# A change to a kernel

A Trainium2 kernel in Tile for eight cores. Each change is traced through the code before it is run; then its result is given, and at the end why.

## The inputs

From the reference program:

~~~python
D_MODEL = 1024
BATCH = 1
SEQ = 512
DEPTH = 1
POOL_WIDTH = D_MODEL // 2
POOL_WINDOWS = (2, 4, 8, 16)
N_POOL_GROUPS = len(POOL_WINDOWS)
POOL_GROUP = POOL_WIDTH // N_POOL_GROUPS
HEAD_DIM = 64
N_HEADS = (D_MODEL // 2) // HEAD_DIM
N_KV = 2
HEADS_PER_KV = N_HEADS // N_KV
Q_WIDTH = N_HEADS * HEAD_DIM
KV_WIDTH = N_KV * HEAD_DIM
CMP_STRIDE = 16
CMP_BLOCK = 2 * CMP_STRIDE
CMP_HIDDEN = 4 * HEAD_DIM
SLC_BLOCK = 64
N_SELECT = 16
WINDOW = 512
Q_BLOCK = SLC_BLOCK
ALIBI_MAX = 8.0
MIX_SIZES = (POOL_WIDTH, Q_WIDTH, KV_WIDTH, KV_WIDTH, KV_WIDTH, KV_WIDTH, KV_WIDTH, KV_WIDTH, 3 * N_HEADS, 2 * D_MODEL)
MIX_IN = sum(MIX_SIZES)
V_SLOTS = (3, 5, 7)
D_FF = 2816
ALPHA = (2.0 * DEPTH) ** 0.25
BETA = (8.0 * DEPTH) ** -0.25
LN_EPS = 1e-5
NEG = -1e30
FORCE = 1e9
kernel_name = 'hybrid_pool_nsa_macaron_block'
~~~

The reference program's inputs, by name, type and shape, before any split over the cores:

~~~text
x: bfloat16 [1, 512, 1024]
c: bfloat16 [1, 1024]
ln_in_g: bfloat16 [1024]
ln_in_b: bfloat16 [1024]
w_ada: bfloat16 [1, 1024, 9216]
b_ada: bfloat16 [1, 9216]
ffn1_w_in: bfloat16 [1, 1024, 5632]
ffn1_w_out: bfloat16 [1, 2816, 1024]
ln1_g: bfloat16 [1, 1024]
ln1_b: bfloat16 [1, 1024]
w_mix_in: bfloat16 [1, 1024, 3864]
pool_w: bfloat16 [1, 4, 128, 128]
pool_scale: bfloat16 [1, 512]
cmp_pos_k: bfloat16 [1, 32, 64]
cmp_k_w1: bfloat16 [1, 2048, 256]
cmp_k_w2: bfloat16 [1, 256, 64]
cmp_pos_v: bfloat16 [1, 32, 64]
cmp_v_w1: bfloat16 [1, 2048, 256]
cmp_v_w2: bfloat16 [1, 256, 64]
w_branch_a: bfloat16 [1, 512, 1024]
w_branch_b: bfloat16 [1, 512, 1024]
w_mix_out: bfloat16 [1, 1024, 1024]
ln2_g: bfloat16 [1, 1024]
ln2_b: bfloat16 [1, 1024]
ffn2_w_in: bfloat16 [1, 1024, 5632]
ffn2_w_out: bfloat16 [1, 2816, 1024]
ln3_g: bfloat16 [1, 1024]
ln3_b: bfloat16 [1, 1024]
~~~

## The kernel

This version passes the check below.

~~~python
import contextlib
import numpy as np
import ml_dtypes
import concourse.bass as bass
import concourse.tile as tile
from concourse import mybir
BF = mybir.dt.bfloat16
F32 = mybir.dt.float32
ACTF = mybir.ActivationFunctionType
ALU = mybir.AluOpType
AX = mybir.AxisListType
D = 1024
FF = 352
ALPHA = 2.0 ** 0.25
EPS = 1e-5
NEG = -1e30
WINDOWS = (2, 4, 8, 16)
NB = 31
def input_shard_spec():
    return {}
def _tables():
    bf = ml_dtypes.bfloat16
    p = np.arange(128)
    ident = np.eye(128, dtype=np.float32)
    dmask = np.where(p[None, :] <= p[:, None], 0.0, NEG)
    cmask = np.zeros((128, 4, 32), np.float32)
    for t in range(4):
        for n in range(32):
            cmask[:, t, n] = np.where(t * 128 + p >= 16 * n + 31, 0.0, NEG)
    c1 = np.concatenate([ident, dmask, cmask.reshape(128, 128)], 1).astype(bf)
    m4 = np.where((p[:, None] % 32) == (p[None, :] % 32), 1.0 / 1024, 0.0)
    valid = (p >= 31).astype(np.float32)[:, None]
    c2 = np.concatenate([m4, valid, np.full((128, 1), -0.5), np.zeros((128, 1)), np.full((128, 1), EPS)], 1).astype(np.float32)
    band = np.zeros((8, 128, 3, 128), np.float32)
    tt = p[None, :]
    ss = p[:, None]
    for c in range(8):
        w = WINDOWS[c // 2]
        cnt0 = np.minimum(tt + 1, w)
        inwin = (ss <= tt) & (ss > tt - w)
        band[c, :, 0] = np.where(inwin, 1.0 / cnt0, 0.0) - np.eye(128)
        band[c, :, 1] = np.where(inwin, 1.0 / w, 0.0) - np.eye(128)
        band[c, :, 2] = np.where(ss - 128 > tt - w, 1.0 / w, 0.0)
    band = band.reshape(8, 128, 384).astype(bf)
    ka = np.zeros((8, 2, 544), np.float32)
    pos = np.concatenate([np.arange(512), 16 * np.arange(32) + 31])
    for h in range(8):
        sl = 2.0 ** (-(h + 1))
        ka[h, 0] = sl * 64 * (pos // 64)
        ka[h, 1] = sl * (pos % 64)
    return c1, c2, band, ka.astype(bf)
def kernel(tc, ins, outs):
    nc = tc.nc
    pid = nc.partition_id()
    gq = pid // 4
    jj = pid % 4
    g4 = gq * 4
    kvoff = jj * 128 + 1024 + (jj // 3) * 128 + gq * 64
    c1, c2, band_np, ka_np = _tables()
    t_c1 = nc.inline_tensor(c1, name="tc1")
    t_c2 = nc.inline_tensor(c2, name="tc2")
    t_band = nc.inline_tensor(band_np, name="tband")
    t_ka = nc.inline_tensor(ka_np, name="tka")
    with contextlib.ExitStack() as es:
        es.enter_context(nc.allow_non_contiguous_dma(reason="narrow weight slices"))
        es.enter_context(nc.allow_low_precision("bf16 activations"))
        W = es.enter_context(tc.sbuf_pool(name="W", bufs=1))
        X = es.enter_context(tc.sbuf_pool(name="X", bufs=1))
        Bp = es.enter_context(tc.sbuf_pool(name="Bp", bufs=2))
        PM = es.enter_context(tc.psum_pool(name="PM", bufs=6))
        PSU = es.enter_context(tc.psum_pool(name="PSU", bufs=2))
        def ps_mm(shape, dt=F32):
            return PM.tile(shape, dt, name="mm", tag="mm")
        def ps_su(shape, dt=F32):
            return PSU.tile(shape, dt, name="su", tag="su")
        def ps_sm(shape, dt=F32):
            return PM.tile(shape, dt, name="sm", tag="mm")
        sp = nc.sync.dma_start
        aq = nc.scalar.dma_start
        vr1 = W.tile([16, 128], BF, name="vr1")
        vr3 = W.tile([6, 128], BF, name="vr3")
        vrc = W.tile([8, 128], BF, name="vrc")
        vrb = W.tile([3, 128], BF, name="vrb")
        vr2 = W.tile([68, 128], BF, name="vr2")
        def rows(ap, n):
            return ap.rearrange("(a b) -> a b", b=128)
        xin = [X.tile([128, 256], BF, name=f"xin{h}") for h in range(2)]
        xv = ins["x"][0].rearrange("(h s i) (q f) -> h s q i f", h=2, s=8, q=4)
        cc1 = W.tile([128, 384], BF, name="cc1")
        cc2 = W.tile([128, 132], F32, name="cc2")
        bada = ins["b_ada"][0].rearrange("(a b) -> a b", b=128)
        wav = ins["w_ada"][0].rearrange("(kt p) n -> p kt n", p=128)
        wa1 = W.tile([128, 8, 384], BF, name="wa1")
        warm = W.tile([128, 1], F32, name="warm")
        nc.vector.memset(warm[:], 0.0)
        nc.scalar.activation(warm[:], warm[:], ACTF.Tanh)
        sp(out=vrc[:], in_=rows(ins["c"][0], 8))
        aq(out=cc1[:], in_=t_c1[:, :])
        for k in range(0, 8, 2):
            sp(out=wa1[:, k:k + 2, :], in_=wav[:, k:k + 2, bass.ds(pid * 384, 384)])
        aq(out=xin[0][:], in_=xv[0, bass.ds(pid, 1)].rearrange("s q i f -> (s q) i f"))
        aq(out=cc2[:], in_=t_c2[:, :])
        aq(out=vrb[:], in_=bada[bass.ds(pid * 3, 3), :])
        sp(out=xin[1][:], in_=xv[1, bass.ds(pid, 1)].rearrange("s q i f -> (s q) i f"))
        gq_ = nc.gpsimd.dma_start
        gq_(out=vr1[0:8, :], in_=rows(ins["ln_in_g"], 8))
        gq_(out=vr1[8:16, :], in_=rows(ins["ln_in_b"], 8))
        hist = []
        def dep(d, prev):
            tc.add_manual_dep(d.ins, prev.ins.name,
                              mybir.DependencyInfo(mybir.DependencyClass.Sync, mybir.DependencyReason.DATA),
                              reason="pace weight loads")
        def ld(out, in_, cost=0.75, budget=2.3, after=None):
            d = sp(out=out, in_=in_)
            tot = cost
            for prev, pc in reversed(hist):
                tot += pc
                if tot > budget:
                    dep(d, prev)
                    break
            if after is not None:
                dep(d, after)
            hist.append((d, cost))
        def load_ffn(nm, budget, after=None):
            wi = W.tile([128, 8, 2, FF], BF, name=nm + "i")
            v = ins[nm + "_w_in"][0].rearrange("(kt p) (g n) -> p kt g n", p=128, g=2)
            for k in range(8):
                ld(wi[:, k], v[:, k, :, bass.ds(pid * FF, FF)], 0.55, budget, after=after if k == 0 else None)
            wo = W.tile([128, 3, 1024], BF, name=nm + "o")
            vo = ins[nm + "_w_out"][0]
            for k in range(3):
                n = 128 if k < 2 else 96
                ld(wo[:n, k, :], vo[bass.ds(pid * FF + k * 128, n), :], 0.75, budget)
            return wi, wo
        f1i, f1o = load_ffn("ffn1", 2.8)
        ld(vr3[:], bada[bass.ds(pid * 6 + 24, 6), :], 0.05)
        lnr = {}
        def load_lnrow(nm, key):
            t = W.tile([128, 256], BF, name="lr" + key)
            v = ins[nm] if len(ins[nm].shape) == 1 else ins[nm][0]
            ld(t[:], v.rearrange("(q f) -> q f", f=256).unsqueeze(1).to_broadcast([4, 32, 256]), 0.2)
            lnr[key] = t
        load_lnrow("ln_in_g", "g0")
        load_lnrow("ln_in_b", "b0")
        wz = ins["w_mix_in"][0].rearrange("(kt p) n -> p kt n", p=128)
        small = iter([(vr2[i * 8:i * 8 + 8, :], rows(ins[nm][0], 8))
                      for i, nm in enumerate(("ln1_g", "ln1_b", "ln2_g", "ln2_b"))]
                     + [(vr2[32:36, :], rows(ins["pool_scale"][0], 4)),
                        (vr2[36:52, :], ins["cmp_pos_k"][0].rearrange("(a t) d -> a (t d)", t=2)),
                        (vr2[52:68, :], ins["cmp_pos_v"][0].rearrange("(a t) d -> a (t d)", t=2))])
        wa2 = W.tile([128, 8, 768], BF, name="wa2")
        for k in range(0, 8, 2):
            ld(wa2[:, k:k + 2, :], wav[:, k:k + 2, bass.ds(pid * 768 + 3072, 768)], 1.2, 4.8)
            ld(*next(small), 0.05, 6)
        wkq = W.tile([128, 8, 128], BF, name="wkq")
        wtk = W.tile([128, 8, 196], BF, name="wtk")
        ld(wkq[:, :, 0:64], wz[:, :, bass.ds(kvoff, 64)], 0.75, 5)
        ld(wkq[:, :, 64:128], wz[:, :, bass.ds(pid * 64 + 512, 64)], 0.75, 5)
        ld(*next(small), 0.05, 6)
        ld(wtk[:, :, 0:64], wz[:, :, bass.ds(gq * 64 + 1408, 64)], 0.75, 5)
        ld(wtk[:, :, 64:128], wz[:, :, bass.ds(gq * 64 + 1664, 64)], 0.75, 5)
        ld(*next(small), 0.05, 6)
        ld(*next(small), 0.05, 6)
        pw = W.tile([128, 4, 128], BF, name="pw")
        wA = W.tile([128, 4, 128], BF, name="wA")
        w1 = W.tile([128, 2, 16, 32], BF, name="w1")
        w2 = W.tile([64, 8, 64], BF, name="w2")
        wgab = W.tile([128, 8, 256], BF, name="wgab")
        kaug = W.tile([66, 2, 512], BF, name="kaug")
        kcaug = W.tile([66, 32], BF, name="kcaug")
        band = W.tile([128, 384], BF, name="band")
        wab = W.tile([128, 8, 128], BF, name="wab")
        wmo = W.tile([128, 1024], BF, name="wmo")
        def loads_mix(first):
            ld(wtk[:, :, 128:131], wz[:, :, bass.ds(pid * 3 + 1792, 3)], 0.45, 5, after=first)
            ld(wtk[:, :, 131:195], wz[:, :, bass.ds(pid * 64, 64)], 0.75, 5)
            load_lnrow("ln1_g", "g1")
            load_lnrow("ln1_b", "b1")
            ld(pw[:], ins["pool_w"][0].rearrange("g c d -> c g d"), 0.75, 5)
            ld(wA[:], ins["w_branch_a"][0].rearrange("(g p) n -> p g n", p=128)[:, :, bass.ds(pid * 128, 128)], 0.75, 5)
            for ty, nm in enumerate(("k", "v")):
                ld(w1[:, ty], ins[f"cmp_{nm}_w1"][0].rearrange("(m p) n -> p m n", p=128)[:, :, bass.ds(pid * 32, 32)],
                   0.9, 4)
            for ab in range(2):
                for k in range(0, 8, 4):
                    ld(wgab[:, k:k + 4, ab * 128:(ab + 1) * 128],
                       wz[:, k:k + 4, bass.ds(pid * 128 + 1816 + 1024 * ab, 128)], 0.75, 3)
            for br in range(2):
                ld(kaug[64:66, br, :], t_ka[bass.ds(pid, 1), :, 0:512].rearrange("r p f -> p (r f)"), 0.05)
            ld(kcaug[64:66, :], t_ka[bass.ds(pid, 1), :, 512:544].rearrange("r p f -> p (r f)"), 0.05)
            for ty, nm in enumerate(("k", "v")):
                ld(w2[ty * 32:ty * 32 + 32], ins[f"cmp_{nm}_w2"][0].rearrange("(r p) n -> p r n", p=32), 0.2)
        def loads_out(first):
            ld(wmo[:], ins["w_mix_out"][0, bass.ds(pid * 128, 128), :], after=first)
            ld(band[:], t_band[bass.ds(pid, 1), :, :].rearrange("r p f -> p (r f)"), 0.3)
            ld(wab[64:128], ins["w_branch_b"][0].rearrange("(r p) n -> p r n", p=64)[:, :, bass.ds(pid * 128, 128)])
        ident = cc1[:, 0:128]
        dmask = cc1[:, 128:256]
        cmask = cc1[:, 256:384].rearrange("p (t n) -> p t n", t=4)
        m4 = cc2[:, 0:128]
        valid = cc2[:, 128:129]
        mhalf = cc2[:, 129:130]
        zeps = cc2[:, 130:132]
        def mk(nm, shape, dt=BF):
            return [X.tile(shape, dt, name=f"{nm}{h}") for h in range(2)]
        modA = X.tile([128, 8, 3], F32, name="modA")
        modB = X.tile([128, 8, 6], F32, name="modB")
        hall = {s: mk("hall%d" % s, [128, 8, 8, 32]) for s in range(2)}
        hall[2] = hall[0]
        recv = {s: mk("recv%d" % s, [128, 8, 256]) for s in range(2)}
        kvall = mk("kvall", [64, 8, 256])
        glall = mk("glall", [64, 8, 2, 16])
        adall = mk("adall", [128, 8, 256])
        rmix = mk("rmix", [128, 8, 256])
        oall = recv[0]
        shared = [modA[:], modB[:]]
        for l in (hall[0], hall[1], *recv.values(), kvall, glall, adall, rmix):
            shared += [t[:] for t in l]
        cc = es.enter_context(tc.collective(replica_groups=[list(range(8))], shared_outs=shared, sems=24))
        es.enter_context(tc.manual_schedule())
        sem_it = iter(cc.sems)
        def xchg(dst, src, **kw):
            s = next(sem_it)
            inc = cc.remote_dma_broadcast_einops(dst, src, remote_sem=s, **kw)
            cc.wait_inc(s, inc, acquire=[dst])
        def run(g):
            for _ in g:
                pass
        def weave(main, side, at):
            for i, _ in enumerate(main):
                for _ in range(at.count(i)):
                    next(side, None)
            run(side)
        def keep_warm(n):
            ps = ps_mm([128, 384])
            for _ in range(n):
                nc.tensor.matmul(ps[:], ident, cc1[:], start=True, stop=True)
        def cols_of(vr, n, nm):
            ps = ps_sm([128, 128], BF)
            nc.tensor.transpose(ps[:, :n], vr[:n, :], ident[:n, :n])
            cb = W.tile([128, n], BF, name=nm + "b")
            nc.vector.tensor_copy(cb[:], ps[:, :n])
            cf = W.tile([128, n], F32, name=nm + "f")
            nc.vector.tensor_copy(cf[:], cb[:])
            return cb, cf
        def ada(wt, n, bias, dst):
            ps = ps_sm([128, n])
            for i in range(n):
                for k in range(8):
                    mm = nc.tensor.matmul(ps[:, i:i + 1], wt[:, k, i * 128:(i + 1) * 128], cact[:, k:k + 1],
                                          start=(k == 0), stop=(k == 7))
            mine = W.tile([128, n], F32, name=f"adam{n}")
            nc.vector.scalar_tensor_tensor(mine[:], ps[:], 0.5, bias, ALU.mult, ALU.add)
            xchg(dst[:], mine[:], repeat="R p f -> S p R f")
            return mm
        def ab_cols(nm, g, b, scale, shift, eng):
            one = W.tile([128, 8], F32, name=nm + "1")
            eng.tensor_scalar(one[:], scale, 1.0, None, ALU.add)
            A = W.tile([128, 8], F32, name=nm + "A")
            eng.tensor_tensor(A[:], one[:], g, ALU.mult)
            Bc = W.tile([128, 8], F32, name=nm + "B")
            eng.tensor_tensor(Bc[:], one[:], b, ALU.mult)
            eng.tensor_tensor(Bc[:], Bc[:], shift, ALU.add)
            return A, Bc
        def ab_rows(rows_, nm, *args):
            vxs = []
            for v in ab_cols("m" + nm, *args):
                vx = Bp.tile([128, 8, 32], BF, name="vxr")
                nc.gpsimd.tensor_copy(vx[:], v[:].unsqueeze(2).to_broadcast([128, 8, 32]))
                vxs.append(vx)
            yield
            for x, vx in zip("AB", vxs):
                ps = ps_sm([128, 256])
                for q in range(4):
                    for j in range(2):
                        nc.tensor.matmul(ps[q * 32:q * 32 + 32, j * 128:(j + 1) * 128], vx[:, 2 * q + j, :], ident,
                                         start=True, stop=True)
                r = W.tile([128, 256], BF, name=f"row{nm}{x}")
                nc.scalar.copy(r[:], ps[:])
                rows_.append(r)
            yield
        def fold_gate(col, mul, wts):
            vx = Bp.tile([128, 8, 128], BF, name="vxf")
            nc.gpsimd.tensor_copy(vx[:], col.unsqueeze(2).to_broadcast([128, 8, 128]))
            yield
            r = Bp.tile([128, 1024], BF, name="grow")
            for dh in range(2):
                ps = ps_mm([128, 512])
                for k in range(4):
                    nc.tensor.matmul(ps[:, k * 128:(k + 1) * 128], vx[:, dh * 4 + k, :], ident, start=True, stop=True)
                nc.scalar.mul(r[:, dh * 512:(dh + 1) * 512], ps[:], mul)
            yield
            for n, w in wts:
                nc.gpsimd.tensor_tensor(w, w, r[:n], ALU.mult)
                yield
        def ln_stats(y, st):
            s1 = Bp.tile([128, 1], F32, name="s1")
            s2 = Bp.tile([128, 1], F32, name="s2")
            junk = Bp.tile([128, 256], BF, name="junk")
            nc.scalar.activation(junk[:], y, ACTF.Square, accum_out=s2[:])
            nc.vector.reduce_sum(s1[:], y, AX.X)
            yield
            ps = ps_sm([128, 2])
            nc.tensor.matmul(ps[:, 0:1], m4, s1[:], start=True, stop=True)
            nc.tensor.matmul(ps[:, 1:2], m4, s2[:], start=True, stop=True)
            ms = Bp.tile([128, 2], F32, name="ms")
            nc.vector.tensor_tensor(ms[:], ps[:], zeps, ALU.add)
            ve = Bp.tile([128, 1], F32, name="ve")
            nc.vector.scalar_tensor_tensor(ve[:], ms[:, 0:1], ms[:, 0:1], ms[:, 1:2], ALU.mult, ALU.subtract,
                                           reverse1=True)
            rstd = Bp.tile([128, 1], F32, name="rstd")
            nc.gpsimd.tensor_tensor(out=rstd[:], in0=ve[:], in1=mhalf, op=ALU.pow)
            st += [ms[:, 0:1], rstd[:]]
        def alpha_rows(key):
            for v in "gb":
                a = lnr["a" + v + "0"] if key == "2" else W.tile([128, 256], F32, name="la" + v + key)
                nc.gpsimd.tensor_scalar(a[:], lnr[v + key][:], ALPHA, None, ALU.mult)
                lnr["a" + v + key] = a
        def affine(out, y, st, g, b, nm):
            t = Bp.tile([128, 256], F32, name=nm)
            nc.vector.scalar_tensor_tensor(t[:], y, st[0], g, ALU.subtract, ALU.mult)
            nc.vector.scalar_tensor_tensor(out, t[:], st[1], b, ALU.mult, ALU.add)
        def ln_phase(y, dst, key, axl, h, AB=None):
            st = []
            yield from ln_stats(y, st)
            xh = Bp.tile([128, 256], BF, name="xh")
            if AB is None:
                nc.vector.tensor_scalar(xh[:], y, st[0], st[1], ALU.subtract, ALU.mult)
            else:
                affine(xh[:], y, st, AB[0][:], AB[1][:], "axt")
            yield
            pt = ps_sm([128, 2, 128], BF)
            for j in range(2):
                nc.tensor.transpose(pt[:, j, :], xh[:, j * 128:(j + 1) * 128], ident)
            hT = Bp.tile([128, 8, 32], BF, name="hT")
            nc.vector.tensor_copy(hT[:].rearrange("p (q j) i -> p j q i", j=2),
                                  pt[:].rearrange("p j (q i) -> p j q i", q=4))
            xchg(dst[:], hT[:], repeat="R p k i -> S p k R i")
            yield
            ax = X.tile([128, 256], BF, name=f"ax{key}{h}")
            affine(ax[:], y, st, lnr["ag" + key][:], lnr["ab" + key][:], "axt")
            axl[h] = ax
        def modulate(hin, A, Bc):
            hm = hin
            for k in range(8):
                if k in (3, 5, 7):
                    nc.scalar.activation(hm[:, k], hin[:, k], ACTF.Identity, bias=Bc[:, k:k + 1], scale=A[:, k:k + 1])
                else:
                    nc.vector.tensor_scalar(hm[:, k], hin[:, k], A[:, k:k + 1], Bc[:, k:k + 1], ALU.mult, ALU.add)
            return hm
        def sum9(r, ax):
            ps = ps_su([128, 256])
            nc.tensor.matmul(ps[:], ident, ax[:], start=True, stop=False)
            for i in range(8):
                nc.tensor.matmul(ps[:], ident, r[:, i, :], start=False, stop=(i == 7))
            return ps
        evac_n = [0]
        def evac(out, in_):
            evac_n[0] += 1
            if evac_n[0] % 2:
                nc.scalar.copy(out, in_)
            else:
                nc.vector.tensor_copy(out, in_)
        def act_ev(out, in_):
            nc.scalar.copy(out, in_)
        def dve_ev(out, in_):
            nc.vector.tensor_copy(out, in_)
        def ffn(hin, A, Bc, wi, wo, dst, ev=None):
            ev = ev or (act_ev, dve_ev, act_ev, dve_ev, act_ev)
            hm = modulate(hin, A, Bc) if A is not None else hin
            yield
            gT = Bp.tile([128, 3, 256], BF, name="gT")
            for m in range(3):
                M = 128 if m < 2 else 96
                ps = ps_mm([128, 2, 256])
                for gu in range(2):
                    for k in range(8):
                        nc.tensor.matmul(ps[:M, gu, :], wi[:, k, gu, m * 128:m * 128 + M],
                                         hm[:, k].rearrange("p r (t i) -> p t r i", t=2),
                                         start=(k == 0), stop=(k == 7))
                    yield
                th = Bp.tile([128, 256], F32, name="th")
                nc.scalar.activation(th[:M], ps[:M, 0, :], ACTF.Tanh, scale=0.5)
                nc.vector.scalar_tensor_tensor(th[:M], th[:M], 1.0, ps[:M, 0, :], ALU.add, ALU.mult)
                nc.vector.tensor_tensor(gT[:M, m, :], th[:M], ps[:M, 1, :], ALU.mult)
                yield
            snd = Bp.tile([128, 4, 2, 256], BF, name="snd")
            blk = [(0, 0, 512), (1, 0, 512), (2, 0, 512), (3, 0, 256), (3, 256, 256)]
            pso = [ps_mm([128, n]) for _, _, n in blk]
            def part(ps, o, c0, n, ks):
                t, dh = o // 2, o % 2
                for k in ks:
                    K = 128 if k < 2 else 96
                    nc.tensor.matmul(ps[:], gT[:K, k, t * 128:t * 128 + 128],
                                     wo[:K, k, dh * 512 + c0:dh * 512 + c0 + n], start=(k == 0), stop=(k == 2))
            for i, (ps, b) in enumerate(zip(pso, blk)):
                part(ps, *b, (0, 1))
                if i in (1, 4):
                    yield
            for i, (ps, (o, c0, n)) in enumerate(zip(pso, blk)):
                part(ps, o, c0, n, (2,))
                t, q0 = o // 2, (o % 2) * 2 + c0 // 256
                ev[i](snd[:, q0:q0 + n // 256, t, :], ps[:].rearrange("p (q f) -> p q f", f=256))
                if i in (1, 2):
                    yield
            xchg(dst[:], snd[:].rearrange("p q t f -> p (q t) f"), rearrange="R (S k) t f -> S (t k) R f")
            yield
        def ln_after(r, axl, h, dst, key, AB):
            ps = sum9(r, axl[h])
            yield from ln_phase(ps[:], dst, key, axl, h, AB)
        qaug = W.tile([66, 512], BF, name="qaug")
        nc.gpsimd.memset(qaug[64:66, :], 1.0)
        vpad = W.tile([128, 4, 2, 128], BF, name="vpad")
        nc.gpsimd.memset(vpad[:, :, :, 0:64], 0.0)
        upad = W.tile([128, 4, 128], BF, name="upad")
        nc.gpsimd.memset(upad[:, :, 64:128], 0.0)
        vcpad = W.tile([32, 128], BF, name="vcpad")
        nc.gpsimd.memset(vcpad[:, 0:64], 0.0)
        glg = W.tile([64, 8, 32], BF, name="glg")
        ax = [None, None]
        AB1, AB2 = [], []
        _, cf = cols_of(vrc, 8, "vc")
        cth = W.tile([128, 8], F32, name="cth")
        nc.scalar.activation(cth[:], cf[:], ACTF.Tanh, scale=0.5)
        cact = W.tile([128, 8], BF, name="cact")
        nc.vector.scalar_tensor_tensor(cact[:], cth[:], 1.0, cf[:], ALU.add, ALU.mult)
        s0a = ln_phase(xin[0][:], hall[0][0], "0", ax, 0)
        s0b = ln_phase(xin[1][:], hall[0][1], "0", ax, 1)
        next(s0a)
        next(s0a)
        _, bf_ = cols_of(vrb, 3, "vb")
        ada(wa1, 3, bf_[:], modA)
        next(s0a)
        next(s0b)
        v1b, v1f = cols_of(vr1, 16, "v1")
        mA = modA[:].rearrange("p r f -> p (r f)")
        mB = modB[:].rearrange("p r f -> p (r f)")
        A0, B0 = ab_cols("m0", v1f[:, 0:8], v1f[:, 8:16], mA[:, 8:16], mA[:, 0:8], nc.vector)
        keep_warm(9)
        def mixprep():
            pt = ps_mm([128, 4, 128], BF)
            As = Bp.tile([128, 4, 128], BF, name="As", bufs=1)
            for g in range(4):
                nc.tensor.transpose(pt[:, g, :], pw[:, g, :], ident)
                nc.gpsimd.tensor_scalar(As[:, g, :], wA[:, g, :], v2f[:, 32 + g:33 + g], None, ALU.mult)
            pwT = Bp.tile([128, 4, 128], BF, name="pwT", bufs=1)
            nc.scalar.copy(pwT[:], pt[:])
            yield
            pe = ps_mm([128, 4, 128])
            for g in range(4):
                nc.tensor.matmul(pe[:, g, :], pwT[:, g, :], As[:, g, :], start=True, stop=True)
            wv = wab[0:64].rearrange("p (g two) n -> p g two n", two=2)
            nc.scalar.copy(wv[:, :, 0, :], pe[0:64])
            nc.scalar.copy(wv[:, :, 1, :], pe[64:128])
            yield
        fg1 = fold_gate(mA[:, 16:24], 0.25, [(128, f1o[:, 0, :]), (128, f1o[:, 1, :]), (96, f1o[:96, 2, :])])
        f1a = ffn(hall[0][0], A0, B0, f1i, f1o, recv[0][0])
        f1b = ffn(hall[0][1], A0, B0, f1i, f1o, recv[0][1])
        fg2 = fold_gate(mB[:, 16:24], 0.5, [(128, wmo[:])])
        def steps(g, n):
            for _ in range(n):
                next(g)
        next(f1a)
        next(fg1)
        next(f1a)
        next(s0b)
        next(fg1)
        next(f1a)
        next(s0b)
        run(fg1)
        alpha_rows("0")
        steps(f1a, 9)
        next(f1b)
        run(f1a)
        run(s0a)
        l1a = ln_after(recv[0][0], ax, 0, hall[1][0], "1", AB1)
        l1b = ln_after(recv[0][1], ax, 1, hall[1][1], "1", AB1)
        steps(f1b, 1)
        _, v3f = cols_of(vr3, 6, "v3")
        run(s0b)
        steps(f1b, 2)
        loads_mix(ada(wa2, 6, v3f[:], modB))
        steps(f1b, 1)
        v2b, v2f = cols_of(vr2, 68, "v2")
        next(l1a)
        r1 = ab_rows(AB1, "1", v2f[:, 0:8], v2f[:, 8:16], mB[:, 8:16], mB[:, 0:8], nc.gpsimd)
        next(r1)
        steps(f1b, 2)
        run(r1)
        next(l1a)
        steps(f1b, 2)
        next(l1a)
        mp = mixprep()
        next(mp)
        r2 = ab_rows(AB2, "2", v2f[:, 16:24], v2f[:, 24:32], mB[:, 32:40], mB[:, 24:32], nc.gpsimd)
        next(r2)
        next(fg2)
        alpha_rows("1")
        steps(f1b, 2)
        run(f1b)
        kc2 = W.tile([128, 2, 2, 256], BF, name="kc2")
        gts = W.tile([128, 4, 3], F32, name="gts")
        tg = [W.tile([128, 2, 256], F32, name=f"tg{h}") for h in range(2)]
        pb = W.tile([64, 1], F32, name="pb")
        def posbias():
            pbp = ps_sm([64, 1])
            for ty in range(2):
                for m in range(16):
                    c0 = 36 + ty * 16 + m
                    nc.tensor.matmul(pbp[ty * 32:ty * 32 + 32, :], w1[:, ty, m, :], v2b[:, c0:c0 + 1],
                                     start=(m == 0), stop=(m == 15))
            nc.vector.tensor_copy(pb[:], pbp[:])
        zdone = []
        def zstage(h):
            hm = hall[1][h]
            ps = ps_mm([128, 256])
            for k in range(8):
                first = nc.tensor.matmul(ps[:], wkq[:, k, :], hm[:, k], start=(k == 0), stop=(k == 7))
            zdone.append(first)
            kvo = Bp.tile([64, 256], BF, name="kvo")
            nc.vector.tensor_copy(kvo[:], ps[0:64, :])
            xchg(kvall[h][:], kvo[:], repeat="R p f -> S p R f")
            nc.scalar.mul(qaug[0:64, h * 256:(h + 1) * 256], ps[64:128, :], 0.125)
            yield
            for tt in range(2):
                T = 2 * h + tt
                ps = ps_mm([128, 195])
                for k in range(8):
                    nc.tensor.matmul(ps[:], hm[:, k, 4 * tt:4 * tt + 4, :].rearrange("p r i -> p (r i)"),
                                     wtk[:, k, 0:195], start=(k == 0), stop=(k == 7))
                nc.vector.tensor_copy(vpad[:, T, :, 64:128], ps[:, 0:128].rearrange("p (b d) -> p b d", b=2))
                nc.scalar.copy(upad[:, T, 0:64], ps[:, 131:195])
                gt = Bp.tile([128, 3], F32, name="gt")
                nc.scalar.activation(gt[:], ps[:, 128:131], ACTF.Tanh, scale=0.5)
                nc.vector.tensor_scalar(gts[:, T, :], gt[:], 0.5, 0.5, ALU.mult, ALU.add)
                if T == 0:
                    nc.vector.tensor_tensor(gts[:, 0, 0:1], gts[:, 0, 0:1], valid, ALU.mult)
                yield
            for ab in range(2):
                ps = ps_mm([128, 256])
                for k in range(8):
                    nc.tensor.matmul(ps[:], wgab[:, k, ab * 128:(ab + 1) * 128], hm[:, k],
                                     start=(k == 0), stop=(k == 7))
                nc.scalar.activation(tg[h][:, ab, :], ps[:], ACTF.Tanh, scale=0.5)
                yield
        NR = ((0, 15), (15, 31))
        def compress(h):
            kv = kvall[h]
            n0, n1 = NR[h]
            N = n1 - n0
            for par in range(2):
                for ty in range(2):
                    (nc.scalar.copy if par else nc.gpsimd.tensor_copy)(
                        kc2[par * 64:par * 64 + 64, ty, :, h * 128:(h + 1) * 128],
                        kv[:].rearrange("p (g j) (n two) -> p g j n two", g=2, two=2)[:, :, ty, :, par])
            nc.vector.tensor_copy(kaug[0:64, :, h * 256:(h + 1) * 256], kv[:, bass.ds(g4 + 2, 2), :])
            yield
            ps = ps_sm([64, 2, 16])
            for m in range(16):
                s0 = 8 * n0 + m
                for ty in range(2):
                    nc.tensor.matmul(ps[ty * 32:ty * 32 + 32, :, 0:N], w1[:, ty, m, :],
                                     kc2[:, ty, :, s0:s0 + 8 * (N - 1) + 1:8], start=(m == 0), stop=(m == 15))
            xs = Bp.tile([64, 2, 16], F32, name="cx")
            nc.scalar.activation(xs[:, :, 0:N], ps[:, :, 0:N], ACTF.Identity, bias=pb[:])
            x2 = Bp.tile([64, 2, 16], F32, name="cx2")
            nc.scalar.activation(x2[:, :, 0:N], ps[:, :, 0:N], ACTF.Square, bias=pb[:])
            gl = Bp.tile([64, 2, 16], BF, name="gl")
            pl = nc.gpsimd
            if N < 16:
                pl.memset(gl[:, :, N:16], 0.0)
            pl.tensor_scalar(x2[:, :, 0:N], x2[:, :, 0:N], 0.044715, 1.0, ALU.mult, ALU.add)
            pl.tensor_tensor(x2[:, :, 0:N], x2[:, :, 0:N], xs[:, :, 0:N], ALU.mult)
            nc.scalar.activation(x2[:, :, 0:N], x2[:, :, 0:N], ACTF.Tanh, scale=0.7978845608028654)
            yield
            pl.tensor_tensor(x2[:, :, 0:N], x2[:, :, 0:N], xs[:, :, 0:N], ALU.mult)
            pl.tensor_tensor(gl[:, :, 0:N], x2[:, :, 0:N], xs[:, :, 0:N], ALU.add)
            xchg(glall[h][:], gl[:], repeat="R p g n -> S p R g n")
            yield
            nc.vector.tensor_copy(glg[:, :, n0:n1],
                                  glall[h][:, :, bass.ds(gq, 1), 0:N].rearrange("p r g n -> p r (g n)"))
            yield
            pk = ps_sm([64, 16])
            for r in range(8):
                nc.tensor.matmul(pk[:, 0:N], w2[0:32, r, :], glg[0:32, r, n0:n1], start=(r == 0), stop=(r == 7))
            nc.vector.tensor_scalar(kcaug[0:64, n0:n1], pk[:, 0:N], 0.5, None, ALU.mult)
            pv = ps_sm([32, 64])
            for r in range(8):
                nc.tensor.matmul(pv[0:n1, :], glg[32:64, r, 0:n1], w2[32:64, r, :], start=(r == 0), stop=(r == 7))
            nc.vector.tensor_scalar(vcpad[0:n1, 64:128], pv[0:n1, :], 0.5, None, ALU.mult)
            yield
        SM = {}
        PR = {}
        def scores(T):
            nk = 128 * (T + 1)
            qs = qaug[0:66, T * 128:(T + 1) * 128]
            if T % 2 == 0:
                PR[T // 2] = (Bp.tile([128, 2, 3], F32, name="nm"), Bp.tile([128, 2, 3], F32, name="sums"))
            nm, sums = (t[:, T % 2, :] for t in PR[T // 2])
            P = Bp.tile([128, 2, 512], BF, name="P")
            for br in range(2):
                s = ps_mm([128, 512])
                nc.tensor.matmul(s[:, 0:nk], qs, kaug[0:66, br, 0:nk], start=True, stop=False)
                nc.tensor.matmul(s[:, T * 128:nk], ident, dmask, start=False, stop=True)
                nc.vector.reduce_max(nm[:, br + 1:br + 2], s[:, 0:nk], AX.X, negate=True)
                nc.scalar.activation(P[:, br, 0:nk], s[:, 0:nk], ACTF.Exp, bias=nm[:, br + 1:br + 2],
                                     accum_out=sums[:, br + 1:br + 2])
            SM[T] = P
        def cscores(h):
            n1 = NR[h][1]
            tiles = (2 * h, 2 * h + 1)
            nm, sums = PR[h]
            rs = Bp.tile([128, 2, 3], F32, name="rs")
            dg = Bp.tile([128, 2, 3, 128], BF, name="dg", bufs=1)
            sc = ps_sm([128, 2, 32])
            for i, T in enumerate(tiles):
                nc.tensor.matmul(sc[:, i, 0:n1], qaug[0:66, T * 128:(T + 1) * 128], kcaug[0:66, 0:n1],
                                 start=True, stop=False)
                nc.tensor.matmul(sc[:, i, 0:n1], ident, cmask[:, T, 0:n1], start=False, stop=True)
            nc.vector.reduce_max(nm[:, :, 0], sc[:, :, 0:n1], AX.X, negate=True)
            Pc = Bp.tile([128, 2, 32], BF, name="Pc")
            for i in range(2):
                nc.scalar.activation(Pc[:, i, 0:n1], sc[:, i, 0:n1], ACTF.Exp, bias=nm[:, i, 0:1],
                                     accum_out=sums[:, i, 0:1])
            yield
            nc.vector.reciprocal(rs[:], sums[:])
            nc.vector.tensor_tensor(rs[:], rs[:], gts[:, tiles[0]:tiles[1] + 1, :], ALU.mult)
            for i, T in enumerate(tiles):
                for b in (1, 2, 0):
                    if i and b:
                        nc.scalar.mul(dg[:, i, b, :], ident, rs[:, i, b:b + 1])
                    else:
                        nc.vector.tensor_scalar(dg[:, i, b, :], ident, rs[:, i, b:b + 1], None, ALU.mult)
                SM[T] = (SM[T], Pc[:, i, :], dg[:, i])
            yield
        def values(T, ad, evac=evac):
            P, Pc, dg = SM.pop(T)
            n1 = NR[T // 2][1]
            nk = 128 * (T + 1)
            PT = Bp.tile([128, 2, 512], BF, name="PT")
            PTc = Bp.tile([32, 128], BF, name="PTc")
            for br in range(2):
                pt = ps_mm([128, 512])
                for kb in range(T + 1):
                    nc.tensor.matmul(pt[:, kb * 128:(kb + 1) * 128], P[:, br, kb * 128:(kb + 1) * 128],
                                     dg[:, br + 1, :], start=True, stop=True)
                evac(PT[:, br, 0:nk], pt[:, 0:nk])
            ptc = ps_sm([32, 128])
            nc.tensor.matmul(ptc[0:n1, :], Pc[:, 0:n1], dg[:, 0, :], start=True, stop=True)
            evac(PTc[0:n1, :], ptc[0:n1, :])
            yield
            o = ps_sm([128, 128])
            mms = [(upad[:, T, :], band[:, 0:128] if T == 0 else band[:, 128:256])]
            if T:
                mms.append((upad[:, T - 1, :], band[:, 256:384]))
            for br in range(2):
                for kb in range(T + 1):
                    mms.append((vpad[:, kb, br, :], PT[:, br, kb * 128:(kb + 1) * 128]))
            mms.append((vcpad[0:n1, :], PTc[0:n1, :]))
            for i, (l, r) in enumerate(mms):
                nc.tensor.matmul(o[:], l, r, start=(i == 0), stop=(i == len(mms) - 1))
            (dve_ev if T % 2 else act_ev)(ad[:, (T % 2) * 128:(T % 2) * 128 + 128], o[:])
            yield
        def branches(h):
            pa = ps_mm([128, 256])
            pbk = ps_mm([128, 256])
            for r in range(8):
                nc.tensor.matmul(pa[:], wab[0:64, r, :], adall[h][0:64, r, :], start=(r == 0), stop=(r == 7))
                nc.tensor.matmul(pbk[:], wab[64:128, r, :], adall[h][64:128, r, :], start=(r == 0), stop=(r == 7))
            yT = Bp.tile([128, 2, 8, 16], BF, name="yT")
            ya = Bp.tile([128, 2, 8, 16], F32, name="ya")
            yb = Bp.tile([128, 2, 8, 16], F32, name="yb")
            def sub(ap, t):
                return ap.rearrange("p (s t k) -> p t s k", t=2, k=16)[:, t]
            for t in range(2):
                nc.vector.scalar_tensor_tensor(ya[:, t], sub(tg[h][:, 0, :], t), 1.0, sub(pa[:], t), ALU.add, ALU.mult)
                nc.vector.scalar_tensor_tensor(yb[:, t], sub(tg[h][:, 1, :], t), 1.0, sub(pbk[:], t), ALU.add, ALU.mult)
                nc.gpsimd.tensor_tensor(yT[:, t], ya[:, t], yb[:, t], ALU.add)
            yield
            snd = Bp.tile([128, 4, 2, 256], BF, name="snd")
            for t, dh, c0, n, e in ((0, 0, 0, 512, act_ev), (0, 1, 0, 512, dve_ev), (1, 0, 0, 512, act_ev),
                                    (1, 1, 0, 256, dve_ev), (1, 1, 256, 256, act_ev)):
                ps = ps_mm([128, n])
                nc.tensor.matmul(ps[:], yT[:, t].rearrange("p s k -> p (s k)"),
                                 wmo[:, dh * 512 + c0:dh * 512 + c0 + n], start=True, stop=True)
                q0 = dh * 2 + c0 // 256
                e(snd[:, q0:q0 + n // 256, t, :], ps[:].rearrange("p (q f) -> p q f", f=256))
            xchg(rmix[h][:], snd[:].rearrange("p q t f -> p (q t) f"), rearrange="R (S k) t f -> S (t k) R f")
            yield
            yield from ln_after(rmix[h], ax, h, hall[2][h], "2", AB2)
        za, zb = zstage(0), zstage(1)
        ca, cb = compress(0), compress(1)
        ba, bb = branches(0), branches(1)
        next(za)
        loads_out(zdone[0])
        next(za)
        next(mp)
        next(za)
        run(l1a)
        next(ca)
        next(l1b)
        posbias()
        next(ca)
        next(fg2)
        next(l1b)
        next(ca)
        next(za)
        next(l1b)
        scores(0)
        scores(1)
        run(fg2)
        run(ca)
        run(cscores(0))
        next(zb)
        next(za)
        f2i, f2o = load_ffn("ffn2", 2.2, after=zdone[1])
        load_lnrow("ln2_g", "g2")
        load_lnrow("ln2_b", "b2")
        load_lnrow("ln3_g", "g3")
        load_lnrow("ln3_b", "b3")
        fg3 = fold_gate(mB[:, 40:48], 0.25, [(128, f2o[:, 0, :]), (128, f2o[:, 1, :]), (96, f2o[:96, 2, :])])
        ad = Bp.tile([128, 256], BF, name="ad")
        v0, v1 = values(0, ad), values(1, ad)
        next(v0)
        next(v1)
        keep_warm(1)
        run(v0)
        run(v1)
        xchg(adall[0][:], ad[:], repeat="R p f -> S p R f")
        next(cb)
        next(fg3)
        next(zb)
        next(zb)
        next(cb)
        next(cb)
        run(r2)
        scores(2)
        scores(3)
        next(ba)
        keep_warm(5)
        next(cb)
        run(cb)
        next(ba)
        run(cscores(1))
        next(zb)
        next(fg3)
        next(fg3)
        next(zb)
        next(ba)
        ad = Bp.tile([128, 256], BF, name="ad")
        v2, v3 = values(2, ad), values(3, ad, act_ev)
        next(v2)
        next(ba)
        next(v3)
        run(v2)
        next(ba)
        run(v3)
        xchg(adall[1][:], ad[:], repeat="R p f -> S p R f")
        run(fg3)
        run(l1b)
        keep_warm(8)
        ov = outs[0][0].rearrange("(h r i) (q f) -> h q i r f", h=2, r=8, q=4)
        def ln3(h):
            ps = sum9(recv[1][h], ax[h])
            res = []
            yield from ln_stats(ps[:], res)
            of = Bp.tile([128, 256], BF, name="of")
            affine(of[:], ps[:], res, lnr["g3"][:], lnr["b3"][:], "axt")
            xchg(oall[h][:], of[:], repeat="R p f -> S p R f")
            for q in range(4):
                e = nc.scalar if h and q % 2 else nc.sync
                e.dma_start(out=ov[h, q], in_=oall[h][q * 32:q * 32 + 32])
        f2a = ffn(hall[2][0], None, None, f2i, f2o, recv[1][0], (act_ev, act_ev, dve_ev, act_ev, dve_ev))
        f2b = ffn(hall[2][1], None, None, f2i, f2o, recv[1][1])
        next(f2a)
        steps(f2a, 1)
        next(bb)
        steps(f2a, 2)
        next(bb)
        alpha_rows("2")
        run(ba)
        steps(f2a, 4)
        next(bb)
        steps(f2a, 1)
        next(bb)
        steps(f2a, 3)
        next(bb)
        run(f2a)
        run(bb)
        keep_warm(6)
        l3a = ln3(0)
        next(f2b)
        steps(f2b, 5)
        next(l3a)
        steps(f2b, 2)
        run(l3a)
        steps(f2b, 2)
        run(l3a)
        run(f2b)
        keep_warm(10)
        run(ln3(1))
~~~

## The check

Each version is built for the chip and then run in the instruction-level simulator with its race detector on. The run must end, and the outputs must be finite and agree with the reference within bounds. A version can fail by a data race, a semaphore race, a deadlock, NaN or inf, wrong values, a read of memory that it has not written, or a refusal by the build. The simulator fills memory that was never written with NaN and refuses most reads of bytes that still belong to an earlier tile. Tile gives a tile its slot at its first write; tiles of one tag take their slots in the order in which the code first writes them, while other ready work may be reordered; a deadlock over slots is found when the kernel is built.

## Change 1, to the kernel above

~~~diff
--- before.py
+++ after.py
@@ -30,7 +30,7 @@
     c1 = np.concatenate([ident, dmask, cmask.reshape(128, 128)], 1).astype(bf)
     m4 = np.where((p[:, None] % 32) == (p[None, :] % 32), 1.0 / 1024, 0.0)
     valid = (p >= 31).astype(np.float32)[:, None]
-    c2 = np.concatenate([m4, valid, np.full((128, 1), -0.5), np.zeros((128, 1)), np.full((128, 1), EPS)], 1).astype(np.float32)
+    c2 = np.concatenate([m4, valid, np.full((128, 1), -0.5), np.zeros((128, 1)), np.full((128, 1), 256 * EPS)], 1).astype(np.float32)
     band = np.zeros((8, 128, 3, 128), np.float32)
     tt = p[None, :]
     ss = p[:, None]
@@ -294,17 +294,14 @@
                 nc.gpsimd.tensor_tensor(w, w, r[:n], ALU.mult)
                 yield
         def ln_stats(y, st):
-            s1 = Bp.tile([128, 1], F32, name="s1")
-            s2 = Bp.tile([128, 1], F32, name="s2")
+            ss = Bp.tile([128, 2], F32, name="ss")
             junk = Bp.tile([128, 256], BF, name="junk")
-            nc.scalar.activation(junk[:], y, ACTF.Square, accum_out=s2[:])
-            nc.vector.reduce_sum(s1[:], y, AX.X)
-            yield
-            ps = ps_sm([128, 2])
-            nc.tensor.matmul(ps[:, 0:1], m4, s1[:], start=True, stop=True)
-            nc.tensor.matmul(ps[:, 1:2], m4, s2[:], start=True, stop=True)
-            ms = Bp.tile([128, 2], F32, name="ms")
-            nc.vector.tensor_tensor(ms[:], ps[:], zeps, ALU.add)
+            nc.scalar.activation(junk[:], y, ACTF.Square, accum_out=ss[:, 1:2])
+            nc.vector.reduce_sum(ss[:, 0:1], y, AX.X)
+            yield
+            ms = ps_sm([128, 2])
+            nc.tensor.matmul(ms[:], m4, zeps, start=True, stop=False)
+            nc.tensor.matmul(ms[:], m4, ss[:], start=False, stop=True)
             ve = Bp.tile([128, 1], F32, name="ve")
             nc.vector.scalar_tensor_tensor(ve[:], ms[:, 0:1], ms[:, 0:1], ms[:, 1:2], ALU.mult, ALU.subtract,
                                            reverse1=True)
~~~

### Trace

1. The diff in order.
   - `_tables`: the last column of `c2` goes from `EPS` to `256 * EPS`. It feeds `zeps = cc2[:, 130:132]`.
   - `ln_stats`, sums: `s1` and `s2` merge into one SBUF tile `ss` [128, 2]. ACT writes column 1 and DVE writes column 0.
   - `ln_stats`, matmuls: `ms` leaves SBUF (`Bp`, two slots). It becomes `ps_sm([128, 2])`, a PSUM tile of pool `PM`, tag `mm`, six slots. Two fp32 matmuls fill it, and the `tensor_tensor` with `zeps` goes.
   - Unchanged lines now read PSUM: the `ve` instruction, and `st += [ms[:, 0:1], rstd[:]]` with its users.

2. Value of the constant. `m4` holds 1/1024 wherever p and p' agree mod 32, so each output sums four rows. For column 1 that gives 4 × 256·EPS / 1024 = EPS; column 0 gives 0. `zeps` has no other reader in the kernel. The arithmetic is unchanged.

3. Accumulation. The first matmul writes both columns with `start=True`, and the second adds both with `start=False`. Both name the same 128 partitions and two columns. The Trainium skill (PSUM) says the first clears the written bits over its bank and quadrants and overwrites, and the next accumulates where the bits are set. No other group shares that bank while the tile lives. The value is the intended mean and E[y²] + EPS.

4. Are both `ss` columns written before they are read? `accum_out=ss[:, 1:2]` and `reduce_sum(ss[:, 0:1], ...)` cover them, in that generator's earlier section. Tile orders the matmul after both. `ss` in `_tables` is a local of another function. Nothing unwritten is read.

5. Operands of `ve`. The line is `scalar_tensor_tensor(ve[:], ms[:, 0:1], ms[:, 0:1], ms[:, 1:2], ALU.mult, ALU.subtract, reverse1=True)`. The middle operand is a pointer scalar. The first and last are tensor inputs, and both are now in PSUM. The Trainium skill (PSUM) allows VectorE one tensor input from PSUM; with two, the second reads as zeros and no error is reported. Then `ve` = 0 − mean², which is not positive, and `pow` with −0.5 would give NaN or inf. Whether the builder or simulator checks or models this is not in the printed lines. It is a fault on the chip whichever way they treat it.

6. Other readers of `ms`. `affine` passes `st[0]` as a pointer scalar beside `y`, and pointer scalars do not count toward that limit. GpSimd reads `ve` and `mhalf`, both SBUF. These close.

7. How long does `ms` now hold an `mm` slot? In the old code the PSUM tile was released right after the `zeps` add. Now `st[0]` is last read in the final section of `ln_phase`: `affine(ax[:], y, st, lnr["ag" + key][:], ...)`, after the exchange and its yield. The slot stays taken until that section is issued.

8. First trips. `s0a` gets two `next` calls; the second writes its `ms` and `xh`. A third writes `pt` and sends. `s0b` gets its first `next`. Then `next(f1a)`, `next(fg1)`, `next(f1a)`, `next(s0b)`: this second step of `s0b` writes its own `ms`. After one more `f1a` step, `next(s0b)` transposes and sends. Two `mm` slots are now held. `run(s0a)` comes only after `run(f1a)`, and `run(s0b)` comes after that.

9. `f1a` in the middle. Its yields number 1 for modulate, then 3 for each m, which makes 10. The eleventh and twelfth fall in the first pass over `pso`. Three calls have been made, so `steps(f1a, 9)` reaches 12: the whole loop `part(ps, *b, (0, 1))` over five blocks. `pso` has five tiles of tag `mm`. No evacuation takes place until the second loop, which adds k = 2 with `stop` and calls `ev[i]`.

10. Slots there: two `ms` plus five `pso` makes 7 against `bufs=6`. The first four `pso` tiles take the four remaining slots. `pso[4]` needs a seventh at its first matmul.
   - `pso[0]` is released by its evacuation, which waits for its k = 2 matmul, placed after `pso[4]`'s first matmul on TensorE.
   - The `ms` of `s0a` is released by the DVE `affine` of `run(s0a)`, written after `f1a`'s DVE evacuations of `pso[1]` and `pso[3]`.
   - The `ms` of `s0b` is released later still.

   In written order each release stands behind the write that needs it. That is a cycle.

11. Can reordering break it? The `affine` of `s0a` depends only on `xin`, its statistics and `alpha_rows("0")`, so it is data-ready before `pso[4]`. A free scheduler could lift it. But the kernel enters `tc.manual_schedule()` before any of this and places its work by counted `steps`, so the written order is the order to expect. The cycle then stands; some room for doubt remains.

12. Later places. `f1b`'s five blocks meet only the `ms` of `l1a`: 6 of 6, which fits, and `pt` of `mixprep` is copied out first. `f2a` runs `ba` out before its blocks, but they meet the `ms` of `bb` and, at the `next(bb)` just before `run(f2a)`, its `pt` too: 7 against 6. `f1a` is the first place with 7.

13. Weighing. The sums, the constant and the accumulation hold. Two faults remain: two PSUM tensor inputs in `ve`, and seven live `mm` tiles over six slots during `f1a` and again during `f2a`. The first could appear as a refusal or as NaN, depending on unprinted behaviour. The second follows from counted lines in the written order and is met when the kernel is built, before any value is computed. The forecast is a deadlock over the `mm` slots.

Verdict before the run: it deadlocks (chance of passing: 8 in 100).

### Result

The version deadlocked.

~~~text
concourse.bass_interp.DeadlockException: Deadlock detected!
Tile mm_426 (needed by I-435, InstMatmult from kernel.py::391) is waiting for a slot of tag 'mm' (without tag= or offset=, a tile's tag is its name) of pool 'PM' (bufs=6); all of that tag's slots are held by mm_422, mm_423, mm_424, mm_425, sm_233, sm_331.
If the tiles on a line above must be live at the same time, raise bufs= for their tag or give some of them another tag.
~~~

## Why change 1 failed

Another version passed the same check. Against the failing version:

~~~diff
--- before.py
+++ after.py
@@ -30,7 +30,7 @@
     c1 = np.concatenate([ident, dmask, cmask.reshape(128, 128)], 1).astype(bf)
     m4 = np.where((p[:, None] % 32) == (p[None, :] % 32), 1.0 / 1024, 0.0)
     valid = (p >= 31).astype(np.float32)[:, None]
-    c2 = np.concatenate([m4, valid, np.full((128, 1), -0.5), np.zeros((128, 1)), np.full((128, 1), 256 * EPS)], 1).astype(np.float32)
+    c2 = np.concatenate([m4, valid, np.full((128, 1), -0.5), np.zeros((128, 1)), np.full((128, 1), EPS)], 1).astype(np.float32)
     band = np.zeros((8, 128, 3, 128), np.float32)
     tt = p[None, :]
     ss = p[:, None]
@@ -299,9 +299,10 @@
             nc.scalar.activation(junk[:], y, ACTF.Square, accum_out=ss[:, 1:2])
             nc.vector.reduce_sum(ss[:, 0:1], y, AX.X)
             yield
-            ms = ps_sm([128, 2])
-            nc.tensor.matmul(ms[:], m4, zeps, start=True, stop=False)
-            nc.tensor.matmul(ms[:], m4, ss[:], start=False, stop=True)
+            ps = ps_sm([128, 2])
+            nc.tensor.matmul(ps[:], m4, ss[:], start=True, stop=True)
+            ms = Bp.tile([128, 2], F32, name="ms")
+            nc.vector.tensor_tensor(ms[:], ps[:], zeps, ALU.add)
             ve = Bp.tile([128, 1], F32, name="ve")
             nc.vector.scalar_tensor_tensor(ve[:], ms[:, 0:1], ms[:, 0:1], ms[:, 1:2], ALU.mult, ALU.subtract,
                                            reverse1=True)
~~~

`ms = ps_sm([128, 2])` puts the statistics in tag `mm` of `PM`, `bufs=6`. `st += [ms[:, 0:1], rstd[:]]` keeps that tile live until the final section of `ln_phase`, where `affine(ax[:], y, st, ...)` reads it. `s0a` and `s0b` have both written `ms` before `steps(f1a, 9)`, while `run(s0a)` and `run(s0b)` come after `run(f1a)`. Thus two slots are held, likely `sm_233` and `sm_331`.

The nine steps take `f1a` from yield 3 to yield 12, through the first loop over `pso`: five tiles of tag `mm`. Four, likely `mm_422` to `mm_425`, fill the pool; the first matmul of the fifth, likely `mm_426`, needs a seventh slot. A `pso` slot is freed only after its k = 2 matmul and evacuation, both written after that matmul; the `ms` slots are freed later still. In the written order that is a cycle, and the deadlock shows that no reordering broke it. The rule comes from the message: all six slots are held.

In the repair, `ms = Bp.tile([128, 2], F32, name="ms")` with `nc.vector.tensor_tensor(ms[:], ps[:], zeps, ALU.add)` frees the PSUM slot at once. That cures it. The passing kernel was protected by the same copy.

On a chip. The build stops while the instructions are being ordered, so no program exists and nothing reaches a chip.

The trace in hindsight. Steps 7 to 10 decided it: the longer life of `ms`, the twelfth yield that `f1a` reaches, and 2 + 5 = 7 live tiles over 6 slots. The holders match, two `sm` and four `mm`. Step 11 rested on a guess, that `tc.manual_schedule()` keeps the written order; the result settles that no reordering broke the cycle.

Step 5's second fault stands by the Trainium skill's PSUM page: `ve` took `ms[:, 0:1]` and `ms[:, 1:2]` as two PSUM tensor inputs, and the second would read as zeros. The build stopped first, so that is not run. The passing version lacks it, since its `ms` is in SBUF.

To carry over. When a change drops a copy out of PSUM and lets later code read the PSUM tile itself, find the tile's last reader in the written order and count the tag's live tiles at every burst in between; also check that no VectorE instruction now takes two PSUM tensor inputs.
